# Overlapping the first layer's token-major "TC" projection with the initial layer norm and transposes, using an early weight load into a separate arena view

A Trainium2 kernel in raw Bass, reviewed for correctness before it was run.

## The reference

~~~python
import math
import jax, jax.numpy as jnp
from jax import lax
import numpy as np
D_MODEL = 1024
BATCH = 1
SEQ = 1024
DEPTH = 2
N_META = 16
BLK = 128
PAD_LEAD = BLK - N_META
D_MIX = 2 * D_MODEL
N_MIXERS = 4
D_GROUP = D_MIX // N_MIXERS
HEAD_DIM = 64
N_HG = D_GROUP // HEAD_DIM
FOX_HEADS = N_HG
MLA_HEADS = N_HG
MLA_NOPE = HEAD_DIM
MLA_ROPE = 32
MLA_V = HEAD_DIM
MLA_Q_RANK = D_MODEL // 4
MLA_KV_RANK = D_MODEL // 8
DSA_HEADS = N_HG
DSA_KV = 2
IDX_HEADS = 8
IDX_DIM = 64
TOPK_MAX = 256
SWA_HEADS = N_HG
SWA_KV = 2
WINDOW = 128
REL_BUCKETS = 32
REL_MAX_DIST = 128
ROPE_BASE = 10000.0
LN_EPS = 1e-5
RMS_EPS = 1e-6
NEG = -1e30
ALPHA = (2 * DEPTH) ** 0.25
BETA = (8 * DEPTH) ** -0.25
IN_COLS = (
    ('a_q', FOX_HEADS * HEAD_DIM), ('a_k', FOX_HEADS * HEAD_DIM), ('a_v', FOX_HEADS * HEAD_DIM),
    ('a_f', FOX_HEADS), ('a_g', D_GROUP),
    ('b_cq', MLA_Q_RANK), ('b_ckv', MLA_KV_RANK), ('b_kr', MLA_ROPE), ('b_g', D_GROUP),
    ('c_q', DSA_HEADS * HEAD_DIM), ('c_k', DSA_KV * HEAD_DIM), ('c_v', DSA_KV * HEAD_DIM),
    ('c_iq', IDX_HEADS * IDX_DIM), ('c_ik', IDX_DIM), ('c_iw', IDX_HEADS), ('c_g', D_GROUP),
    ('d_q', SWA_HEADS * HEAD_DIM), ('d_k', SWA_KV * HEAD_DIM), ('d_v', SWA_KV * HEAD_DIM), ('d_g', D_GROUP),
)
VALUE_COLS = ('a_v', 'c_v', 'd_v')
D_IN = sum(s for _, s in IN_COLS)
kernel_name = 'hymba_fox_mla_dsa_swa_deepnorm'
def split_cols(h):
    out = {}
    off = 0
    for name, size in IN_COLS:
        out[name] = h[..., off:off + size]
        off += size
    return out
def layer_norm(x, g, b):
    xf = x.astype(jnp.float32)
    mu = jnp.mean(xf, axis=-1, keepdims=True)
    var = jnp.mean(jnp.square(xf - mu), axis=-1, keepdims=True)
    y = (xf - mu) * lax.rsqrt(var + LN_EPS) * g.astype(jnp.float32) + b.astype(jnp.float32)
    return y.astype(x.dtype)
def rms_norm(x, g):
    xf = x.astype(jnp.float32)
    y = xf * lax.rsqrt(jnp.mean(jnp.square(xf), axis=-1, keepdims=True) + RMS_EPS) * g.astype(jnp.float32)
    return y.astype(x.dtype)
def rope(x, pos):
    half = x.shape[-1] // 2
    freqs = ROPE_BASE ** (-jnp.arange(half, dtype=jnp.float32) / half)
    ang = pos.astype(jnp.float32)[:, None] * freqs[None, :]
    cos = jnp.cos(ang)[:, None, :]
    sin = jnp.sin(ang)[:, None, :]
    x1 = x[..., :half].astype(jnp.float32)
    x2 = x[..., half:].astype(jnp.float32)
    return jnp.concatenate([x1 * cos - x2 * sin, x1 * sin + x2 * cos], axis=-1).astype(x.dtype)
def t5_bucket(dist):
    n = jnp.maximum(dist, 0)
    max_exact = REL_BUCKETS // 2
    nf = jnp.maximum(n, 1).astype(jnp.float32)
    large = max_exact + (jnp.log(nf / max_exact) / math.log(REL_MAX_DIST / max_exact)
                         * (REL_BUCKETS - max_exact)).astype(jnp.int32)
    large = jnp.minimum(large, REL_BUCKETS - 1)
    return jnp.where(n < max_exact, n, large)
def causal_dense_attention(q, k, v, key_valid, scale, decay=None):
    B, P, H, _ = q.shape
    dv = v.shape[-1]
    nb = P // BLK
    kpos = jnp.arange(P)
    def one_block(i):
        start = i * BLK
        qb = lax.dynamic_slice_in_dim(q, start, BLK, axis=1)
        tpos = start + jnp.arange(BLK)
        logits = jnp.einsum('bqhd,bkhd->bhqk', qb, k, preferred_element_type=jnp.float32) * scale
        if decay is not None:
            cq = lax.dynamic_slice_in_dim(decay, start, BLK, axis=2)
            logits = logits + cq[..., None] - decay[:, :, None, :]
        mask = (kpos[None, :] <= tpos[:, None]) & key_valid[None, :]
        probs = jax.nn.softmax(jnp.where(mask, logits, NEG), axis=-1)
        return jnp.einsum('bhqk,bkhd->bqhd', probs.astype(v.dtype), v)
    out = lax.map(one_block, jnp.arange(nb))
    return jnp.transpose(out, (1, 0, 2, 3, 4)).reshape(B, P, H * dv)
def mla_attention(c_q, c_kv, k_rope, g_q, g_kv, w_uq, w_ukv, pos, key_valid):
    B, P, _ = c_q.shape
    q = (rms_norm(c_q, g_q) @ w_uq).reshape(B, P, MLA_HEADS, MLA_NOPE + MLA_ROPE)
    q = jnp.concatenate([q[..., :MLA_NOPE], rope(q[..., MLA_NOPE:], pos)], axis=-1)
    kv = (rms_norm(c_kv, g_kv) @ w_ukv).reshape(B, P, MLA_HEADS, MLA_NOPE + MLA_V)
    k_pe = jnp.broadcast_to(rope(k_rope[:, :, None, :], pos), (B, P, MLA_HEADS, MLA_ROPE))
    k = jnp.concatenate([kv[..., :MLA_NOPE], k_pe], axis=-1)
    v = kv[..., MLA_NOPE:]
    return causal_dense_attention(q, k, v, key_valid, (MLA_NOPE + MLA_ROPE) ** -0.5)
def dsa_sparse_attention(q, k, v, iq, ik, iw, key_valid, rel_bias_c, top_k):
    B, P, G, R, d = q.shape
    nb = P // BLK
    kpos = jnp.arange(P)
    gather = jax.vmap(lambda arr, idx: arr[idx])
    def one_block(i):
        start = i * BLK
        tpos = start + jnp.arange(BLK)
        qb = lax.dynamic_slice_in_dim(q, start, BLK, axis=1)
        iqb = lax.dynamic_slice_in_dim(iq, start, BLK, axis=1)
        iwb = lax.dynamic_slice_in_dim(iw, start, BLK, axis=1)
        s = jnp.einsum('bqhd,bkd->bqhk', iqb, ik, preferred_element_type=jnp.float32) * IDX_DIM ** -0.5
        score = jnp.einsum('bqhk,bqh->bqk', jax.nn.relu(s), iwb.astype(jnp.float32)) * IDX_HEADS ** -0.5
        adm = (kpos[None, :] <= tpos[:, None]) & key_valid[None, :]
        score = jnp.where(adm[None], score, NEG)
        _, idx = lax.top_k(score, top_k)
        k_sel = gather(k, idx)
        v_sel = gather(v, idx)
        logits = jnp.einsum('bqgrd,bqkgd->bgrqk', qb, k_sel, preferred_element_type=jnp.float32) * d ** -0.5
        bias = rel_bias_c[t5_bucket(tpos[None, :, None] - idx)].astype(jnp.float32)
        bias = bias.reshape(B, BLK, top_k, G, R).transpose(0, 3, 4, 1, 2)
        sel_ok = (idx <= tpos[None, :, None]) & key_valid[idx]
        logits = jnp.where(sel_ok[:, None, None], logits + bias, NEG)
        probs = jax.nn.softmax(logits, axis=-1)
        return jnp.einsum('bgrqk,bqkgd->bqgrd', probs.astype(v.dtype), v_sel)
    out = lax.map(one_block, jnp.arange(nb))
    return jnp.transpose(out, (1, 0, 2, 3, 4, 5)).reshape(B, P, G * R * d)
def sliding_window_sink_attention(q, k, v, key_valid, rel_bias_d, sinks):
    B, P, G, R, d = q.shape
    nb = P // BLK
    qb = q.reshape(B, nb, BLK, G, R, d)
    kb = k.reshape(B, nb, BLK, G, d)
    vb = v.reshape(B, nb, BLK, G, d)
    zero = jnp.zeros_like(kb[:, :1])
    kk = jnp.concatenate([jnp.concatenate([zero, kb[:, :-1]], axis=1), kb], axis=2)
    vv = jnp.concatenate([jnp.concatenate([zero, vb[:, :-1]], axis=1), vb], axis=2)
    qi = jnp.arange(BLK)
    kj = jnp.arange(2 * BLK)
    dist = BLK + qi[:, None] - kj[None, :]
    kabs = (jnp.arange(nb)[:, None] - 1) * BLK + kj[None, :]
    kval = (kabs >= 0) & key_valid[jnp.clip(kabs, 0, P - 1)]
    mask = ((dist >= 0) & (dist < WINDOW))[None] & kval[:, None, :]
    bias = rel_bias_d[t5_bucket(dist)].astype(jnp.float32)
    bias = bias.reshape(BLK, 2 * BLK, G, R).transpose(2, 3, 0, 1)
    logits = jnp.einsum('bnqgrd,bnkgd->bngrqk', qb, kk, preferred_element_type=jnp.float32) * d ** -0.5 + bias
    logits = jnp.where(mask[None, :, None, None], logits, NEG)
    sink = sinks.astype(jnp.float32).reshape(G, R)[None, None, :, :, None, None]
    m = jnp.maximum(jnp.max(logits, axis=-1, keepdims=True), sink)
    e = jnp.exp(logits - m)
    probs = e / (jnp.sum(e, axis=-1, keepdims=True) + jnp.exp(sink - m))
    out = jnp.einsum('bngrqk,bnkgd->bnqgrd', probs.astype(v.dtype), vv)
    return out.reshape(B, P, G * R * d)
def hybrid_layer(x, pos, key_valid, rel_bias, top_k, w_in, b_f, g_q, g_kv, w_uq, w_ukv, sinks, w_out, ln_g, ln_b):
    B, P, _ = x.shape
    h = split_cols(x @ w_in)
    qa = h['a_q'].reshape(B, P, FOX_HEADS, HEAD_DIM)
    ka = h['a_k'].reshape(B, P, FOX_HEADS, HEAD_DIM)
    va = h['a_v'].reshape(B, P, FOX_HEADS, HEAD_DIM)
    logf = jax.nn.log_sigmoid(h['a_f'].astype(jnp.float32) + b_f.astype(jnp.float32))
    decay = jnp.transpose(jnp.cumsum(logf, axis=1), (0, 2, 1))
    out_a = causal_dense_attention(qa, ka, va, key_valid, HEAD_DIM ** -0.5, decay)
    out_b = mla_attention(h['b_cq'], h['b_ckv'], h['b_kr'], g_q, g_kv, w_uq, w_ukv, pos, key_valid)
    rc = DSA_HEADS // DSA_KV
    out_c = dsa_sparse_attention(
        h['c_q'].reshape(B, P, DSA_KV, rc, HEAD_DIM),
        h['c_k'].reshape(B, P, DSA_KV, HEAD_DIM),
        h['c_v'].reshape(B, P, DSA_KV, HEAD_DIM),
        h['c_iq'].reshape(B, P, IDX_HEADS, IDX_DIM), h['c_ik'], h['c_iw'],
        key_valid, rel_bias[:, :DSA_HEADS], top_k)
    rd = SWA_HEADS // SWA_KV
    out_d = sliding_window_sink_attention(
        h['d_q'].reshape(B, P, SWA_KV, rd, HEAD_DIM),
        h['d_k'].reshape(B, P, SWA_KV, HEAD_DIM),
        h['d_v'].reshape(B, P, SWA_KV, HEAD_DIM),
        key_valid, rel_bias[:, DSA_HEADS:], sinks)
    mixed = jnp.concatenate([
        out_a * jax.nn.silu(h['a_g']), out_b * jax.nn.silu(h['b_g']),
        out_c * jax.nn.silu(h['c_g']), out_d * jax.nn.silu(h['d_g'])], axis=-1)
    y = mixed @ w_out
    return layer_norm(ALPHA * x + y, ln_g, ln_b)
def setup_inputs(seed: int = 0) -> dict:
    key = jax.random.key(seed)
    ks = jax.random.split(key, 16)
    f32 = jnp.float32
    col_scale = jnp.asarray(np.concatenate(
        [np.full((s,), BETA if name in VALUE_COLS else 1.0, dtype=np.float32) for name, s in IN_COLS]))
    ukv_scale = jnp.concatenate([jnp.ones((MLA_HEADS, MLA_NOPE), f32),
                                 jnp.full((MLA_HEADS, MLA_V), BETA, f32)], axis=-1).reshape(-1)
    return {
        'x': jax.random.normal(ks[0], (BATCH, SEQ, D_MODEL), f32),
        'meta_tokens': jax.random.normal(ks[1], (N_META, D_MODEL), f32),
        'ln0_g': 1.0 + 0.02 * jax.random.normal(ks[2], (D_MODEL,), f32),
        'ln0_b': 0.02 * jax.random.normal(ks[3], (D_MODEL,), f32),
        'rel_bias': 0.5 * jax.random.normal(ks[4], (REL_BUCKETS, DSA_HEADS + SWA_HEADS), f32),
        'w_in': jax.random.normal(ks[5], (DEPTH, D_MODEL, D_IN), f32) * D_MODEL ** -0.5 * col_scale,
        'b_f': 1.0 + 0.1 * jax.random.normal(ks[6], (DEPTH, FOX_HEADS), f32),
        'mla_gq': 1.0 + 0.02 * jax.random.normal(ks[7], (DEPTH, MLA_Q_RANK), f32),
        'mla_gkv': 1.0 + 0.02 * jax.random.normal(ks[8], (DEPTH, MLA_KV_RANK), f32),
        'w_uq': jax.random.normal(ks[9], (DEPTH, MLA_Q_RANK, MLA_HEADS * (MLA_NOPE + MLA_ROPE)), f32) * MLA_Q_RANK ** -0.5,
        'w_ukv': jax.random.normal(ks[10], (DEPTH, MLA_KV_RANK, MLA_HEADS * (MLA_NOPE + MLA_V)), f32) * MLA_KV_RANK ** -0.5 * ukv_scale,
        'sinks': 0.5 * jax.random.normal(ks[11], (DEPTH, SWA_HEADS), f32),
        'w_out': jax.random.normal(ks[12], (DEPTH, D_MIX, D_MODEL), f32) * D_MIX ** -0.5 * BETA,
        'ln_g': 1.0 + 0.02 * jax.random.normal(ks[13], (DEPTH, D_MODEL), f32),
        'ln_b': 0.02 * jax.random.normal(ks[14], (DEPTH, D_MODEL), f32),
    }
def reference(x, meta_tokens, ln0_g, ln0_b, rel_bias, w_in, b_f, mla_gq, mla_gkv, w_uq, w_ukv, sinks, w_out, ln_g, ln_b):
    B, S, D = x.shape
    lead = jnp.concatenate([jnp.zeros((B, PAD_LEAD, D), x.dtype),
                            jnp.broadcast_to(meta_tokens[None].astype(x.dtype), (B, N_META, D))], axis=1)
    h = jnp.concatenate([lead, x], axis=1)
    P = h.shape[1]
    pos = jnp.arange(P) - PAD_LEAD
    key_valid = pos >= 0
    top_k = min(TOPK_MAX, S // 4)
    h = layer_norm(h, ln0_g, ln0_b)
    for l in range(DEPTH):
        h = hybrid_layer(h, pos, key_valid, rel_bias, top_k, w_in[l], b_f[l], mla_gq[l], mla_gkv[l],
                         w_uq[l], w_ukv[l], sinks[l], w_out[l], ln_g[l], ln_b[l])
    return h[:, BLK:]
_drawn_inputs = setup_inputs
def setup_inputs(seed=0):
    import zlib
    import numpy as np
    out = dict(_drawn_inputs(seed))
    spreads = {}
    factors = {'meta_tokens': 8.0,
     'ln0_g': 2.778,
     'ln0_b': 2.973,
     'rel_bias': 8.0,
     'b_f': 8.0,
     'mla_gq': 8.0,
     'mla_gkv': 8.0,
     'w_uq': 6.925,
     'w_ukv': 4.798,
     'sinks': 8.0}
    for name, (base, spread) in spreads.items():
        noise = np.random.default_rng([zlib.crc32(name.encode()), seed]).standard_normal(out[name].shape)
        drawn = base * np.exp(spread * noise) if base else spread * noise
        out[name] = __import__('jax').numpy.asarray(drawn.astype(out[name].dtype))
    for name, factor in factors.items():
        out[name] = (out[name] * factor).astype(out[name].dtype)
    return out
~~~

## The kernel before

This version passed the check below.

Parts that the change does not touch are left out, as marked.

~~~python
from contextlib import ExitStack
import concourse.bass as bass
from concourse import mybir
F32 = mybir.dt.float32
F32R = mybir.dt.float32r
BF16 = mybir.dt.bfloat16
ALU = mybir.AluOpType
ACT = mybir.ActivationFunctionType
AX = mybir.AxisListType
D_MODEL, SEQ, DEPTH = 1024, 1024, 2
N_META, BLK = 16, 128
PAD = BLK - N_META
NB = SEQ // BLK + 1
NPAD = NB * BLK
NTOK = NPAD - PAD
KT = D_MODEL // BLK
HD, NH = 64, 8
ROPE = 32
Q_RANK, KV_RANK = 256, 128
TOPK = 256
ALPHA = (2 * DEPTH) ** 0.25
LN_EPS, RMS_EPS = 1e-5, 1e-6
NEG = -1e30
TAKEN = -3e38
A_SCALE = HD ** -0.5
B_SCALE = (HD + ROPE) ** -0.5
IW_SCALE = NH ** -0.5
CHUNKS = [(0, 348), (348, 348), (696, 344)]
LAG = 2
ORDER = [8, 7, 0, 4, 3, 2, 1, 6, 5]
BANK = {8: 0, 7: 0, 0: 2, 4: 2, 3: 0, 2: 1, 1: 0, 6: 2, 5: 0}
MT_PER_LAYER = 40
LINE = 384
TOP_OPS = (NB - 2) * (TOPK // 4)
# ... lines 35 to 42 left out
    if br == "D":
        bank = ORDER.index(i) % 3
    elif br == "I":
        bank = {8: 0, 7: 0, 6: 2, 5: 0, 4: 2, 3: 0, 2: 1}[i]
    else:
        bank = BANK[i]
    return k0, n, nb, n // nb, bank
def key_slots(br, i):
    if br == "D":
        return [(0, 0)] if i == 0 else ([(i - 1, 9), (i, 7)] if i % 2 else [(i - 1, 7), (i, 8)])
    return [(k, 8 if (k == i and i and i % 2 == 0) else k) for k in range(i + 1)]
def pair_slots(br, a):
    if a == 0:
        return [(0, 0)]
    if br == "D":
        return [(2 * a - 2, 9), (2 * a - 1, 7), (2 * a, 8)]
    return [(k, k) for k in range(2 * a)] + [(2 * a, 8)]
class Plan:
    def __init__(self):
        self.items = []
        self.n = dict(pj=0, step=0, ix=0, tg=0, og=0, wt=0, ln=0, cum=0, ms=0, yy=0, pu=0, cn=0, pv=0, ds=0, pj_act=0, pj_dve=0, hi=0)
        self.bank_owner = [None] * 4
        self.row_owner = [None] * 3
        self.hunit = 0
        self.ring = 0
        self.parts = {}
        self.xt_end = {}
        for b in range(NB):
            self.layer_norm(-1, b)
            if b:
                self.x_transpose(-1, b - 1)
        self.x_transpose(-1, NB - 1)
        for l in range(DEPTH):
            self.layer(l)
    def add(self, kind, **kw):
        kw["kind"] = kind
        kw["upto"] = dict(self.n)
        self.items.append(kw)
        return kw
    def take(self, key, k=1):
        v = self.n[key]
        self.n[key] += k
        return v
    def banks(self, which, event):
        old = [self.bank_owner[b] for b in which if self.bank_owner[b]]
        for b in which:
            self.bank_owner[b] = event
        return latest(old)
    def row(self, event):
        r = self.take("pu") % 3
        old = self.row_owner[r]
        self.row_owner[r] = event
        return r, latest([old] if old else [])
    def pj_groups(self, count, by="act", bank=None):
        out = []
        for _ in range(count):
            g, k = self.take("pj"), self.take("pj_" + by)
            c = bank
            if bank is None:
                c = self.ring
                self.ring = (self.ring + 1) % 4
            out.append((g, c, self.banks([c], ("pj_" + by, k + 1)), k + 1))
        return out
    def mt(self, l, what, **kw):
        self.part(l, self.take("wt"), what, [0, 1, 2], **kw)
    def part(self, l, wt, what, chunks, bank=None, **kw):
        self.parts[wt] = self.parts.get(wt, 0) + len(chunks)
        self.add("mt", l=l, what=what, wt=wt, chunks=[CHUNKS[c] for c in chunks], last=self.parts[wt] == 3,
                 groups=self.pj_groups(len(chunks), "dve", bank),
                 hi=self.take("hi", len(chunks)) if what not in ("G", "KR") else None, **kw)
    def tm(self, l, what):
        for b in range(NB):
            self.add("tm", l=l, what=what, b=b, groups=self.pj_groups(1), cn=NB * l + b)
            if what == "TB" and b:
                self.add("ct", l=l, b=b - 1, cn=NB * l + b - 1, tg=self.take("tg"))
        if what == "TB":
            self.add("ct", l=l, b=NB - 1, cn=NB * l + NB - 1, tg=self.take("tg"))
    def ms(self, l, what):
        self.add("ms", l=l, what=what, ms=self.take("ms"))
    def layer_norm(self, l, b):
        ln = self.take("ln")
        self.add("ln", l=l, b=b, ln=ln, xprev=self.xt_end.get(ln - 2))
    def x_transpose(self, l, b):
        ln = (l + 1) * NB + b
        tg = self.take("tg", 2)
        self.xt_end[ln] = tg + 2
        self.add("xt", l=l, b=b, ln=ln, tg=tg)
    def layer(self, l):
        self.add("start", l=l)
        self.tm(l, "TC")
        cum = self.take("cum")
        self.add("cum", l=l, cum=cum, waits=self.banks([0, 1, 2], ("cum_free", cum + 1)))
        self.mt(l, "IK")
        self.mt(l, "IQ", p=0)
        for p in range(4):
            for e in range(2):
                for i in range(2, NB):
                    ix = self.take("ix")
                    k0, n, nb, w, bank = score_shape("I", i)
                    waits = self.banks(range(bank, bank + nb), ("relu_done", ix + 1))
                    row, rwaits = self.row(("acc_done", ix + 1))
                    self.add("ix", l=l, p=p, e=e, i=i, ix=ix, n=n, nb=nb, w=w, bank=bank, waits=waits,
                             row=row, rwaits=rwaits, first=(p == 0 and e == 0), last=(p == 3 and e == 1))
                    if e == 1 and i == 4 and p < 3:
                        self.mt(l, "IQ", p=p + 1)
        self.tm(l, "TA")
        self.ms(l, "A")
        self.pending, self.pv_next, self.rec_next = [], None, None
        self.mt(l, "AQK", h=0)
        for h in range(NH):
            self.head(l, "A", h)
        self.mt(l, "K", br="D")
        for h in range(NH):
            if h == 0:
                self.mt(l, "Q", br="D", p=0)
            self.head(l, "D", h)
        self.flush()
        self.tm(l, "TB")
        self.add("uw", l=l)
        self.ms(l, "B")
        self.tm(l, "VB")
        self.mt(l, "KR")
        for h in range(NH):
# ... lines 166 to 179 left out
        for b in range(first, NB):
            yy = self.take("yy")
            bank = 2 * (yy % 2)
            self.add("y", l=l, b=b, yy=yy, bank=bank, waits=self.banks([bank, bank + 1], ("y_free", yy + 1)),
                     first=(b == first))
            self.layer_norm(l, b)
# ... lines 186 to 189 left out
    def lagged(self):
        s = self.pending.pop(0)
        self.add("tp", **s)
        self.values()
        if s["i"] % 2 or s["i"] == 0:
            self.pv_next = s
    def values(self):
# ... lines 197 to 209 left out
    def head(self, l, br, h):
# ... lines 211 to 241 left out
        for i in ORDER:
# ... lines 243 to 250 left out
            og = self.n["og"]
            if i % 2 or i == 0:
                self.take("og")
            s = dict(l=l, br=br, h=h, i=i, step=step, k0=k0, n=n, nb=nb, w=w, bank=bank, waits=waits,
# ... lines 255 to 268 left out
    def k_latent(self, l, p, chunks, bank=None):
        self.add("kb", l=l, p=p, chunks=[CHUNKS[c] for c in chunks], groups=self.pj_groups(len(chunks), "act", bank))
    def q_latent(self, l, h, chunks, bank=None):
        self.add("qb", l=l, h=h, chunks=[CHUNKS[c] for c in chunks],
                 groups=self.pj_groups(len(chunks), "dve", bank))
def latest(events):
    out = {}
    for name, v in events:
        out[name] = max(out.get(name, 0), v)
    return sorted(out.items())
def build(nc, t_in, out):
    plan = Plan()
    items = plan.items
    resid = [nc.dram_tensor(f"resid{l}", (NTOK, D_MODEL), F32, kind="Internal").ap() for l in range(DEPTH)]
    mixed = [nc.dram_tensor(f"mixed{l}", (16, BLK, NTOK), F32, kind="Internal").ap() for l in range(DEPTH)]
    lines = nc.dram_tensor("lines", (2 * NH, LINE), F32, kind="Internal")
    ctx = ExitStack()
    with ctx:
        def sb(name, shape, dt=F32):
            return ctx.enter_context(nc.sbuf_tensor(name, shape, dt))
        def sem(name):
            return ctx.enter_context(nc.semaphore(name))
        nV, nVC, nPT, nP, nW = NB * 512, NB * 256, 2 * 10 * 256, 3 * NPAD, 2 * KT * BLK
        arena = sb("arena", [BLK, nV + nVC + nPT + nP + nW])
        o = 0
        v_tok = arena[:, o:o + nV].rearrange("p (b c) -> p b c", b=NB); o += nV
        vc_tok = arena[:, o:o + nVC].rearrange("p (b c) -> p b c", b=NB); o += nVC
        probs_t = arena[:, o:o + nPT].rearrange("p (g s q) -> p g s q", g=2, s=10); o += nPT
        probs = arena[:, o:o + nP].rearrange("p (r k) -> p r k", r=3); o += nP
        w_ring = arena[:, o:o + nW].rearrange("p (s k c) -> p s k c", s=2, k=KT); o += nW
        w_out = arena[:, 0:16 * D_MODEL].rearrange("p (k n) -> p k n", k=16)
        with nc.sbuf_tensor("qk", [BLK, 4 * NTOK], F32) as qk:
            pass
        q_t = [qk[:, e * NTOK:(e + 1) * NTOK] for e in range(2)]
        k_t = [qk[:, (2 + e) * NTOK:(3 + e) * NTOK] for e in range(2)]
        parts = sb("parts", [BLK, 6, NTOK], F32R)
        qs, k_hi, k_lo = parts[:, 0:2], parts[:, 2:4], parts[:, 4:6]
        mix_in = qk[:, 0:4096].rearrange("p (r k t) -> p r k t", r=2, k=16)
        vw = sb("vw", [BLK, KT * 512])
        u_q = vw[:, 0:2048].rearrange("p (k c) -> p k c", k=2)
        u_k = vw[:, 2048:2560]
        u_v = vw[:, 2560:3072]
        ln_g, ln_b = vw[:, 0:1024], vw[:, 1024:2048]
        z_sum = vw[:, 2048:4096].rearrange("p (r n) -> p r n", r=2)
        s_off = {}
        so = 0
        for i in range(2, NB):
            s_off[i] = so
            so += keys_of(i)
        score = sb("score", [BLK, so])
        res_in = score[:, 0:2048].rearrange("p (r n) -> p r n", r=2)
        x_new = score[:, 2048:4096].rearrange("p (r n) -> p r n", r=2)
        xT = sb("xT", [BLK, KT, NPAD])
        with nc.sbuf_tensor("cT", [BLK, 3, NPAD], F32) as cT:
            pass
        fox = sb("fox", [BLK, 3, NPAD], F32R)
        head_rows = fox[:, 1, 0:NH * BLK]
        decay = fox[:, 2]
# ... lines 327 to 331 left out
        rope_t = sb("rope_t", [BLK, NTOK])
        cn = gate[:, 0:2 * (Q_RANK + KV_RANK)].rearrange("p (r c) -> p r c", r=2)
        ident = sb("ident", [BLK, BLK])
        anti = sb("anti", [BLK, BLK], F32R)
# ... lines 336 to 366 left out
        ps_s = ctx.enter_context(nc.psum_tensor("ps_s", [BLK, 4, 512], F32))
        ps_t = ctx.enter_context(nc.psum_tensor("ps_t", [BLK, 2, 512], F32))
        ps_o = ctx.enter_context(nc.psum_tensor("ps_o", [BLK, 2, 512], F32))
        rtmp = sb("rtmp", [BLK, 348])
        anti_in = rtmp[:, 0:BLK]
        names = """pj_full pj_act pj_dve s_full relu_full relu_done acc_done max_done exp_done es_done
                   nrm_done t_full pv_done o_free y_full y_free cum_in cum_full cum_free cum_stored
                   ms_done mask_done ln_var ln_rs ln_done dve_chain pool_chain act_chain half_done gate_in
                   cn_raw cn_rs cn_done consts line_full line_ready line_stored lnp_ld fe_in fe_out top_step
                   zero_done small_done hi_done bias_done up_ld decay_hi decay_done""".split()
        S = {n: sem(n) for n in names}
# ... lines 378 to 383 left out
        x_st = [sem(f"x_st{i}") for i in range(2)]
        vw_ld = sem("vw_ld")
        wo_ld = [sem(f"wo_ld{i}") for i in range(4)]
        block = ctx.enter_context(nc.Block())
        def vw_need(l, what):
            return 16 * (6 * l + {"TC": 1, "TA": 2, "TB": 3, "VB": 6}[what])
        w_used, vw_used, head_end, head_of = {}, {}, {}, {}
        for it in items:
            if it["kind"] == "mt":
                w_used[it["wt"]] = it["groups"][-1][0] + 1
            if it["kind"] == "tm":
                vw_used[(it["l"], it["what"])] = it["groups"][-1][0] + 1
            if it["kind"] == "qb":
                vw_used[(it["l"], "U")] = it["groups"][-1][0] + 1
            if it["kind"] == "qk":
                if it["hu"] is not None:
                    head_end[it["hu"]] = it["step"] + 1
                    head_of[it["hu"]] = (it["l"], it["br"], it["h"])
        ct_end = {it["cn"]: it["tg"] + 1 for it in items if it["kind"] == "ct"}
        c_end = {it["l"]: it["step"] + 1 for it in items if it["kind"] == "qk" and it["br"] == "C"}
        gate_ready, at = {}, 0
        for it in items:
            if it["kind"] == "mt" and it["what"] == "G":
                at = it["groups"][-1][3]
            if it["kind"] == "pv":
                gate_ready[it["og"]] = at
# ... lines 410 to 412 left out
        for it in items:
            if it["kind"] in ("xt", "ct", "tp"):
                for tg in range(it["tg"], it["tg"] + {"xt": 2, "ct": 1}.get(it["kind"], it.get("ntg"))):
                    by_act.append((tg, tg % 2 == 0 or it.get("br") in ("A", "D")))
        by_act = [v for _, v in sorted(by_act)]
        def all_left(eng, n):
# ... lines 419 to 445 left out
        def _(sp):
            for dst, src in ((ident, "ident"), (anti_in, "anti"), (upper1, "upper1"), (rel, "rel_bias"),
                             (rope_t, "rope_t"), (bf, "b_f")):
                sp.dma_start(dst[:], t_in[src]).then_inc(S["consts"], 16)
            sp.dma_start(onehot, t_in["onehot"]).then_inc(S["consts"], 16)
            sp.dma_start(lmask, t_in["lmask"]).then_inc(S["consts"], 16)
            sp.dma_start(small[:, 0:24], t_in["small"]).then_inc(S["consts"], 16)
            sp.dma_start(head_row, t_in["head_row"]).then_inc(S["consts"], 16)
            def load_ln(l):
                sp.dma_start(ln_g, t_in["ln_g"][lnset(l)]).then_inc(S["lnp_ld"], 16)
                sp.dma_start(ln_b, t_in["ln_b"][lnset(l)]).then_inc(S["lnp_ld"], 16)
            def load_w_out(l, j):
                sp.dma_start(w_out[:, 4 * j:4 * j + 4, :], t_in["w_out"][l, :, 4 * j:4 * j + 4, :]
                             ).then_inc(wo_ld[j], 16)
            def store_lines():
# ... lines 461 to 464 left out
            def load_w(wt):
                if wt >= DEPTH * MT_PER_LAYER:
                    return
                if wt >= 2:
                    sp.wait_ge(S["pj_full"], w_used[wt - 2])
                sp.dma_start(w_ring[:, wt % 2], t_in["w_feat"][wt // MT_PER_LAYER, wt % MT_PER_LAYER]
                             ).then_inc(w_ld[wt % 2], 16)
            def load_hankel(hu):
                if hu >= 2 * DEPTH * NH:
                    return
                if hu:
                    sp.wait_ge(S["bias_done"], hu)
                l, br, h = head_of[hu]
                src = bass.AP(lines, ((0 if br == "C" else NH) + h) * LINE, [[1, BLK], [1, 256]])
                sp.dma_start(hankel[:], src).then_inc(h_ld, 16)
            load_ln(-1)
            x_dram = t_in["x"]
            store_lines()
            for it in items:
                kind, l = it["kind"], it["l"]
                if kind == "ln":
                    ln, b = it["ln"], it["b"]
                    M = ln_rows(b)
                    if l < 0:
                        if ln >= 2:
                            sp.wait_ge(S["ln_done"], ln - 1)
                        src = t_in["meta_tokens"] if b == 0 else x_dram[0, BLK * (b - 1):BLK * b, :]
                        sp.dma_start(res_in[0:M, ln % 2, :], src).then_inc(r_ld[ln % 2], 16)
                    done = [(ln - 1, b - 1)] if b > (1 if l == DEPTH - 1 else 0) else []
                    if b == NB - 1:
                        done.append((ln, b))
                    for n, c in done:
                        sp.wait_ge(S["ln_done"], n + 1)
                        M = ln_rows(c)
                        dst = resid[l + 1][tok0(c):tok0(c) + M, :] if l < DEPTH - 1 else out[0, BLK * (c - 1):BLK * c, :]
                        sp.dma_start(dst, x_new[0:M, n % 2, :]).then_inc(x_st[n % 2], 16)
                if kind == "start":
                    sp.wait_ge(S["ln_done"], it["upto"]["ln"])
                    sp.wait_ge(S["y_free"], it["upto"]["yy"]) if l > 0 else None
                    sp.dma_start(vw[:, 0:KT * 272], t_in["w_tc"][l]).then_inc(vw_ld, 16)
                    if l > 0:
                        sp.wait_ge(S["y_full"], it["upto"]["yy"])
                        sp.dma_start(upper1, t_in["upper1"]).then_inc(S["up_ld"], 16)
                    for j in range(2):
                        wt = it["upto"]["wt"] + j
                        sp.dma_start(w_ring[:, wt % 2], t_in["w_feat"][l, j]).then_inc(w_ld[wt % 2], 16)
                if kind == "cum":
                    sp.wait_ge(S["pj_full"], vw_used[(l, "TC")])
                    sp.dma_start(vw[:, 0:KT * 512], t_in["w_ta"][l]).then_inc(vw_ld, 16)
                if kind == "ms" and it["what"] == "A":
                    sp.wait_ge(S["ms_done"], it["ms"] + 1)
                    sp.wait_ge(S["pj_full"], vw_used[(l, "TA")])
                    sp.dma_start(vw[:, 0:KT * 384], t_in["w_tb"][l]).then_inc(vw_ld, 16)
                    if l == 0:
                        sp.wait_ge(S["line_stored"], 32)
                        load_hankel(0)
                if kind == "mt" and it["last"] and (it["wt"] % MT_PER_LAYER) < MT_PER_LAYER - 2:
                    load_w(it["wt"] + 2)
                if kind == "uw":
                    sp.wait_ge(S["pj_full"], vw_used[(l, "TB")])
                    sp.dma_start(vw[:, 0:2048], t_in["u_q"][l]).then_inc(vw_ld, 16)
                    sp.dma_start(u_k, t_in["u_k"][l]).then_inc(vw_ld, 16)
                    sp.dma_start(u_v, t_in["u_v"][l]).then_inc(vw_ld, 16)
                if kind == "pv":
                    og, a = it["og"], it["a"]
                    r0 = HD * (it["h"] % 2)
                    c0, w = (0, N_META) if a == 0 else (N_META + 256 * (a - 1), 256)
                    tile = "ABCD".index(it["br"]) * 4 + it["h"] // 2
# ... lines 533 to 537 left out
                if kind == "w0":
                    sp.wait_ge(S["pv_done"], it["upto"]["pv"])
                    load_w_out(l, 0)
                if kind == "wo":
                    sp.wait_ge(S["pv_done"], it["upto"]["pv"])
                    load_ln(l)
                    for j in range(2):
                        sp.wait_ge(mx_st[j], 16 * len([g for g in range(it["upto"]["og"]) if g % 2 == j]))
                    for j in range(2):
                        sp.wait_ge(x_st[j], 16 * len([n for n in range(it["upto"]["ln"]) if n % 2 == j]))
                if kind == "y":
                    yy, b, ln = it["yy"], it["b"], it["upto"]["ln"]
                    M = ln_rows(b)
                    if yy >= 2:
                        sp.wait_ge(S["y_full"], yy - 1)
                    sp.wait_ge(S["ln_done"], ln - 1)
                    sp.dma_start(mix_in[:, yy % 2, :, 0:M], mixed[l][:, :, tok0(b):tok0(b) + M]
                                 .rearrange("k p t -> p k t")).then_inc(mb_ld[yy % 2], 16)
                    sp.dma_start(res_in[0:M, ln % 2, :], resid[l][tok0(b):tok0(b) + M, :]).then_inc(r_ld[ln % 2], 16)
                    if it["first"]:
                        for j in range(1, 4):
                            load_w_out(l, j)
            for j in range(2):
                sp.wait_ge(x_st[j], 16 * len([n for n in range(plan.n["ln"]) if n % 2 == j]))
        @block.tensor
        def _(pe):
            pe.wait_ge(S["consts"], 16 * 10)
            pe.wait_ge(S["small_done"], 1)
            pe.matmul(ps_o[0:NH, 0, 0:LINE], rel[:, 0:NH], onehot[:, 0:LINE], start=True, stop=True)
            pe.matmul(ps_o[0:NH, 1, 0:LINE], rel[:, NH:2 * NH], onehot[:, LINE:2 * LINE],
                      start=True, stop=True).then_inc(S["line_full"], 1)
            for it in items:
                kind, l = it["kind"], it["l"]
                if kind == "xt":
                    M = ln_rows(it["b"])
                    pe.wait_ge(S["ln_done"], it["ln"] + 1)
                    for j in range(2):
                        tg = it["tg"] + j
                        bank_left(pe, tg)
                        for c in range(4):
                            k = 4 * j + c
                            mm = pe.transpose(ps_t[:, tg % 2, c * BLK:c * BLK + M],
                                              x_new[0:M, it["ln"] % 2, k * BLK:(k + 1) * BLK], ident[0:M, 0:M])
                        mm.then_inc(S["t_full"], 1)
                elif kind == "tm":
                    b, what = it["b"], it["what"]
                    g, bank, free, _ = it["groups"][0]
                    if b == 0:
                        pe.wait_ge(vw_ld, vw_need(l, what))
                        all_left(pe, it["upto"]["tg"])
                    waits(pe, free)
                    if what == "VB":
                        mm = pe.matmul(ps_s[:, bank, 0:512], cT[:, 2, b * BLK:(b + 1) * BLK], u_v,
                                       start=True, stop=True)
                    else:
                        n = {"TC": 272, "TA": 512, "TB": 384}[what]
                        wv = vw[:, 0:KT * n].rearrange("p (k n) -> p k n", k=KT)
                        for k in range(KT):
                            mm = pe.matmul(ps_s[:, bank, 0:n], xT[:, k, b * BLK:(b + 1) * BLK], wv[:, k, :],
                                           start=(k == 0), stop=(k == KT - 1))
                    mm.then_inc(S["pj_full"], 1)
                elif kind == "ct":
                    tg = it["tg"]
                    pe.wait_ge(S["cn_done"], it["cn"] + 1)
                    bank_left(pe, tg)
                    for j in range(3):
                        mm = pe.transpose(ps_t[:, tg % 2, j * BLK:(j + 1) * BLK],
                                          cn[:, it["cn"] % 2, j * BLK:(j + 1) * BLK], ident[:])
                    mm.then_inc(S["t_full"], 1)
                elif kind == "cum":
                    pe.wait_ge(S["cum_in"], it["cum"] + 1)
                    if l > 0:
                        pe.wait_ge(S["up_ld"], 16 * l)
                    waits(pe, it["waits"])
                    for c in range(3):
                        for b in range(3 * c + 3):
                            j = max(b - 3 * c, 0)
                            src = upper1[:, 0:(3 - j) * BLK] if b >= 3 * c else upper1[:, BLK:4 * BLK]
                            mm = pe.matmul(ps_s[0:NH, c, j * BLK:3 * BLK], f3[5][:, b, :], src,
                                           start=(b == 0), stop=True, skip_group_check=(b > 0))
                    mm.then_inc(S["cum_full"], 1)
                elif kind == "mt":
                    wt = it["wt"]
                    pe.wait_ge(w_ld[wt % 2], 16 * (wt // 2 + 1))
                    for (g, bank, free, _), (c0, w) in zip(it["groups"], it["chunks"]):
                        waits(pe, free)
                        for k in range(KT):
                            mm = pe.matmul(ps_s[:, bank, 0:w], w_ring[:, wt % 2, k, :],
                                           xT[:, k, PAD + c0:PAD + c0 + w], start=(k == 0), stop=(k == KT - 1))
                        mm.then_inc(S["pj_full"], 1)
                elif kind == "qb":
                    for (g, bank, free, _), (c0, w) in zip(it["groups"], it["chunks"]):
                        waits(pe, free)
                        for k in range(2):
# ... lines 632 to 634 left out
                elif kind == "kb":
                    for (g, bank, free, _), (c0, w) in zip(it["groups"], it["chunks"]):
                        waits(pe, free)
                        pe.matmul(ps_s[:, bank, 0:w], u_k[:, it["p"] * BLK:(it["p"] + 1) * BLK],
                                  cT[:, 2, PAD + c0:PAD + c0 + w], start=True, stop=True).then_inc(S["pj_full"], 1)
                elif kind == "ix":
                    i, w = it["i"], it["w"]
                    if i == 2:
                        waits(pe, [(n, it["upto"][n]) for n in ("pj_act", "pj_dve") if it["upto"][n]])
                    waits(pe, it["waits"])
                    q = parts[:, 4 * (it["p"] % 2) + it["e"], tok0(i):tok0(i) + BLK]
# ... lines 646 to 650 left out
                elif kind == "qk":
                    br, h, i, w, nb = it["br"], it["h"], it["i"], it["w"], it["nb"]
                    M, r0 = (N_META, PAD) if i == 0 else (BLK, 0)
                    if i == NB - 1:
                        waits(pe, [(n, it["upto"][n]) for n in ("pj_act", "pj_dve") if it["upto"][n]])
                        pe.wait_ge(S["ms_done"], it["upto"]["ms"])
                        if br == "A":
                            pe.wait_ge(S["decay_done"], l + 1)
# ... lines 659 to 671 left out
                    for c in range(nb):
# ... lines 673 to 677 left out
                        if c == nb - 1:
                            if br in "AB" or (br == "C" and i < 2):
                                extra.append((dst[:, w - min(w, M):w], ident_b[:, r0:r0 + M], tri_b[:, r0:BLK]))
                            if br in "CD":
# ... lines 682 to 691 left out
                elif kind == "tp":
                    M = ln_rows(it["i"])
# ... lines 694 to 718 left out
                elif kind == "y":
                    yy, bank = it["yy"], it["bank"]
                    M = ln_rows(it["b"])
                    pe.wait_ge(mb_ld[yy % 2], 16 * (yy // 2 + 1))
                    waits(pe, it["waits"])
                    for k in range(16):
                        if it["first"] and k % 4 == 0:
                            pe.wait_ge(wo_ld[k // 4], 16 * (l + 1))
                        for half in range(2):
                            mm = pe.matmul(ps_s[0:M, bank + half, :], mix_in[:, yy % 2, k, 0:M],
                                           w_out[:, k, half * 512:(half + 1) * 512],
                                           start=(k == 0), stop=(k == 15))
                    mm.then_inc(S["y_full"], 1)
        @block.scalar
        def _(act):
# ... lines 734 to 743 left out
            for it in order:
                kind, l = it["kind"], it["l"]
                if kind == "xt":
                    b = it["b"]
                    M = ln_rows(b)
                    for tg in (it["tg"], it["tg"] + 1):
                        if by_act[tg]:
# ... lines 751 to 753 left out
                            nc.scalar.activation(xT[:, k:k + 4, col0(b):col0(b) + M], src, ACT.Copy).then_inc(t_act, 1)
                elif kind == "tm":
                    b, what = it["b"], it["what"]
                    g, bank, _, nth = it["groups"][0]
                    act.wait_ge(S["pj_full"], g + 1)
                    if what == "TB" and b == 0 and it["upto"]["pv"]:
                        act.wait_ge(S["o_free"], it["upto"]["pv"])
                    if what == "TC":
                        nc.scalar.activation(vc_tok[:, b, :], ps_s[:, bank, 0:256], ACT.Copy)
# ... lines 763 to 795 left out
                elif kind == "mt":
                    what = it["what"]
                    for (g, bank, _, nth), (c0, w) in zip(it["groups"], it["chunks"]):
# ... lines 799 to 819 left out
                        elif what == "G":
                            if it["upto"]["pv"]:
                                act.wait_ge(S["o_free"], it["upto"]["pv"])
                            a = nc.scalar.activation(gate[:, cs], ps, ACT.Tanh, scale=0.5)
                            done = S["gate_in"]
# ... lines 825 to 844 left out
                elif kind == "qk":
                    br, i, step = it["br"], it["i"], it["step"]
                    M = ln_rows(i)
# ... lines 848 to 858 left out
                elif kind == "tp":
                    i, og = it["i"], it["og"]
                    M = ln_rows(i)
                    c0 = BLK if (i and i % 2 == 0) else 0
                    if og >= 2:
                        act.wait_ge(S["pv_done"], og - 1)
                    act.wait_ge(S["ms_done"], it["upto"]["ms"])
                    for j in range(it["ntg"]):
                        tg = it["tg"] + j
# ... lines 868 to 875 left out
        def _(dve):
# ... lines 877 to 913 left out
            for it in items:
                kind, l = it["kind"], it["l"]
                if kind == "ln":
# ... lines 917 to 924 left out
                    if l >= 0:
                        dve.wait_ge(S["y_full"], it["upto"]["yy"])
                        bank = 2 * ((it["upto"]["yy"] - 1) % 2)
                        z = z_sum[0:M, r, :]
                        dve.scalar_tensor_tensor(z, res_in[0:M, r, :], ALPHA,
                                                 ps_s[0:M, bank:bank + 2, :].rearrange("p a b -> p (a b)"),
                                                 ALU.mult, ALU.add).then_inc(S["y_free"], 1)
                        dve.wait_ge(S["y_free"], it["upto"]["yy"])
                    for j in range(2):
                        st = dve.bn_stats(stats[0:M, r, 6 * j:6 * j + 6], z[:, 512 * j:512 * (j + 1)])
# ... lines 935 to 943 left out
                    link(dve.tensor_tensor(xn, xn, ln_g[0:M, :], ALU.mult))
                    dve.tensor_tensor(xn, xn, ln_b[0:M, :], ALU.add).then_inc(S["ln_done"], 1)
                elif kind == "cum":
                    dve.wait_ge(S["pj_act"], it["upto"]["pj_act"])
                    dve.tensor_scalar(iws, fz[:, :, NH:2 * NH], IW_SCALE, None, ALU.mult)
                    link(dve.tensor_tensor(f3[0], fz[:, :, 0:NH], bf[:, 72 * l:72 * (l + 1)]
# ... lines 950 to 970 left out
                elif kind == "ix":
# ... lines 972 to 976 left out
                    if it["first"]:
                        if i == 2:
                            for j in range(2):
                                dve.wait_ge(x_st[j], 16 * len([m for m in range(it["upto"]["ln"]) if m % 2 == j]))
                            dve.wait_ge(S["t_full"], it["upto"]["tg"])
                        dve.tensor_scalar(sc, src, w, None, ALU.mult).then_inc(S["acc_done"], 1)
                    else:
# ... lines 984 to 1038 left out
                elif kind == "xt":
                    b = it["b"]
                    M = ln_rows(b)
# ... lines 1042 to 1047 left out
                elif kind == "tp":
                    i, og = it["i"], it["og"]
                    M = ln_rows(i)
                    c0 = BLK if (i and i % 2 == 0) else 0
                    groups = [j for j in range(it["ntg"]) if not by_act[it["tg"] + j]]
                    if groups:
                        if og >= 2:
                            dve.wait_ge(S["pv_done"], og - 1)
                        dve.wait_ge(S["ms_done"], it["upto"]["ms"])
                    for j in groups:
                        tg = it["tg"] + j
# ... lines 1059 to 1077 left out
                elif kind == "qk":
                    br, step = it["br"], it["step"]
                    M = ln_rows(it["i"])
# ... lines 1081 to 1093 left out
                elif kind == "rec":
                    step = it["step"]
                    M = ln_rows(it["i"])
# ... lines 1097 to 1117 left out
        def _(pool):
# ... lines 1119 to 1136 left out
            for it in items:
# ... lines 1138 to 1145 left out
                elif kind == "tm" and it["what"] == "TB":
                    r = it["cn"] % 2
                    pool.wait_ge(S["pj_act"], it["groups"][0][3])
                    if it["cn"] >= 2:
                        pool.wait_ge(S["cn_done"], it["cn"] - 1)
                    link(nc.gpsimd.tensor_scalar(crs[:, r, 0:1], cstat[:, r, 0:1], 1.0 / Q_RANK, RMS_EPS,
                                                 ALU.mult, ALU.add))
# ... lines 1153 to 1155 left out
                    nc.gpsimd.tensor_tensor(crs[:, r, 1:2], crs[:, r, 1:2], halfneg, ALU.pow).then_inc(S["cn_rs"], 1)
                    pool.wait_ge(S["cn_rs"], it["cn"] + 1)
                elif kind == "cum":
                    pool.wait_ge(S["line_stored"], 32)
# ... lines 1160 to 1170 left out
                elif kind == "ms":
                    what = it["what"]
                    if what == "A":
                        pool.wait_ge(S["relu_full"], it["upto"]["ix"])
                        pool.wait_ge(S["relu_done"], it["upto"]["ix"])
                        link(nc.gpsimd.memset(probs[:, :, 0:PAD], 0.0))
                        link(nc.gpsimd.memset(probs_t[:, :, 8, 0:BLK], 0.0))
                        nc.gpsimd.memset(probs_t[:, :, 9, BLK:2 * BLK], 0.0).then_inc(S["ms_done"], 1)
                    else:
                        pool.wait_ge(S["s_full"], it["upto"]["step"])
                        for t in (q_t[0], q_t[1], k_t[0]):
                            link(nc.gpsimd.memset(t[96:BLK, :], 0.0))
# ... lines 1183 to 1220 left out
def kernel(**inputs):
# ... lines 1222 to 1225 left out
    L = DEPTH
# ... lines 1227 to 1254 left out
    arrays["head_row"] = np.tile(np.eye(32, NH, dtype=f32), (BLK // 32, 1)) * (np.arange(BLK) < 64)[:, None].astype(f32)
# ... lines 1256 to 1274 left out
    t_in = {k[3:]: nc.dram_tensor(k, v.shape, mybir.dt.from_np(v.dtype), kind="ExternalInput").ap()
            for k, v in arrays.items()}
    out = nc.dram_tensor("out", (1, SEQ, D_MODEL), F32, kind="ExternalOutput").ap()
# ... lines 1278 to 1281 left out
~~~

## The change

The first layer's token-major projection used to wait until all nine initial layer norms were done, because its weights load over `ln_g` and `ln_b` in `vw`. The change places that one weight set in `w_first`, a view of the `probs_t` part of the arena that is idle so early, and emits `start` before the first layer norm. Each TC block is then issued right after its own block has been transposed, so PE and ScalarE work alongside the layer norm pipeline. Layer 1 keeps the old sequence.

~~~diff
--- before.py
+++ after.py
@@ -66,13 +66,18 @@
         self.hunit = 0
         self.ring = 0
         self.parts = {}
         self.xt_end = {}
+        self.add("start", l=0)
         for b in range(NB):
             self.layer_norm(-1, b)
+            if b >= 2:
+                self.token_block(0, "TC", b - 2)
             if b:
                 self.x_transpose(-1, b - 1)
+        self.token_block(0, "TC", NB - 2)
         self.x_transpose(-1, NB - 1)
+        self.token_block(0, "TC", NB - 1)
         for l in range(DEPTH):
             self.layer(l)
     def add(self, kind, **kw):
         kw["kind"] = kind
@@ -109,11 +114,13 @@
         self.parts[wt] = self.parts.get(wt, 0) + len(chunks)
         self.add("mt", l=l, what=what, wt=wt, chunks=[CHUNKS[c] for c in chunks], last=self.parts[wt] == 3,
                  groups=self.pj_groups(len(chunks), "dve", bank),
                  hi=self.take("hi", len(chunks)) if what not in ("G", "KR") else None, **kw)
+    def token_block(self, l, what, b):
+        self.add("tm", l=l, what=what, b=b, groups=self.pj_groups(1), cn=NB * l + b)
     def tm(self, l, what):
         for b in range(NB):
-            self.add("tm", l=l, what=what, b=b, groups=self.pj_groups(1), cn=NB * l + b)
+            self.token_block(l, what, b)
             if what == "TB" and b:
                 self.add("ct", l=l, b=b - 1, cn=NB * l + b - 1, tg=self.take("tg"))
         if what == "TB":
             self.add("ct", l=l, b=NB - 1, cn=NB * l + NB - 1, tg=self.take("tg"))
@@ -127,10 +134,11 @@
         tg = self.take("tg", 2)
         self.xt_end[ln] = tg + 2
         self.add("xt", l=l, b=b, ln=ln, tg=tg)
     def layer(self, l):
-        self.add("start", l=l)
-        self.tm(l, "TC")
+        if l:
+            self.add("start", l=l)
+            self.tm(l, "TC")
         cum = self.take("cum")
         self.add("cum", l=l, cum=cum, waits=self.banks([0, 1, 2], ("cum_free", cum + 1)))
         self.mt(l, "IK")
         self.mt(l, "IQ", p=0)
@@ -295,8 +303,9 @@
         vc_tok = arena[:, o:o + nVC].rearrange("p (b c) -> p b c", b=NB); o += nVC
         probs_t = arena[:, o:o + nPT].rearrange("p (g s q) -> p g s q", g=2, s=10); o += nPT
         probs = arena[:, o:o + nP].rearrange("p (r k) -> p r k", r=3); o += nP
         w_ring = arena[:, o:o + nW].rearrange("p (s k c) -> p s k c", s=2, k=KT); o += nW
+        w_first = arena[:, nV + nVC:nV + nVC + KT * 272]
         w_out = arena[:, 0:16 * D_MODEL].rearrange("p (k n) -> p k n", k=16)
         with nc.sbuf_tensor("qk", [BLK, 4 * NTOK], F32) as qk:
             pass
         q_t = [qk[:, e * NTOK:(e + 1) * NTOK] for e in range(2)]
@@ -498,12 +507,14 @@
                         M = ln_rows(c)
                         dst = resid[l + 1][tok0(c):tok0(c) + M, :] if l < DEPTH - 1 else out[0, BLK * (c - 1):BLK * c, :]
                         sp.dma_start(dst, x_new[0:M, n % 2, :]).then_inc(x_st[n % 2], 16)
                 if kind == "start":
-                    sp.wait_ge(S["ln_done"], it["upto"]["ln"])
-                    sp.wait_ge(S["y_free"], it["upto"]["yy"]) if l > 0 else None
-                    sp.dma_start(vw[:, 0:KT * 272], t_in["w_tc"][l]).then_inc(vw_ld, 16)
-                    if l > 0:
+                    if l == 0:
+                        sp.dma_start(w_first, t_in["w_tc"][l]).then_inc(vw_ld, 16)
+                    else:
+                        sp.wait_ge(S["ln_done"], it["upto"]["ln"])
+                        sp.wait_ge(S["y_free"], it["upto"]["yy"])
+                        sp.dma_start(vw[:, 0:KT * 272], t_in["w_tc"][l]).then_inc(vw_ld, 16)
                         sp.wait_ge(S["y_full"], it["upto"]["yy"])
                         sp.dma_start(upper1, t_in["upper1"]).then_inc(S["up_ld"], 16)
                     for j in range(2):
                         wt = it["upto"]["wt"] + j
@@ -583,16 +594,17 @@
                     b, what = it["b"], it["what"]
                     g, bank, free, _ = it["groups"][0]
                     if b == 0:
                         pe.wait_ge(vw_ld, vw_need(l, what))
+                    if b == 0 or (l == 0 and what == "TC"):
                         all_left(pe, it["upto"]["tg"])
                     waits(pe, free)
                     if what == "VB":
                         mm = pe.matmul(ps_s[:, bank, 0:512], cT[:, 2, b * BLK:(b + 1) * BLK], u_v,
                                        start=True, stop=True)
                     else:
                         n = {"TC": 272, "TA": 512, "TB": 384}[what]
-                        wv = vw[:, 0:KT * n].rearrange("p (k n) -> p k n", k=KT)
+                        wv = (w_first if l == 0 and what == "TC" else vw[:, 0:KT * n]).rearrange("p (k n) -> p k n", k=KT)
                         for k in range(KT):
                             mm = pe.matmul(ps_s[:, bank, 0:n], xT[:, k, b * BLK:(b + 1) * BLK], wv[:, k, :],
                                            start=(k == 0), stop=(k == KT - 1))
                     mm.then_inc(S["pj_full"], 1)
~~~

## The check

The check is the build for the chip, then a run in the instruction-level simulator with its race detector on. The run must end, and the outputs must be finite and agree with the reference within bounds. The ways it can end:

A. it passes
B. a data race: two accesses to the same memory (SBUF, PSUM or DRAM) that nothing orders, a PSUM bank conflict among them
C. a semaphore race: a wait that different increments can meet, or an increment or clear that is not ordered with a wait and can change what the wait sees
D. deadlock or hang: instructions wait on each other for ever, whether the build finds the cycle, the simulator stops, or the run times out
E. NaN or inf turns up in an output or on the way
F. wrong values: finite, but they differ from the reference by more than the check allows
G. a read of memory that was never written or still holds another tile's data, or an access out of bounds
H. the build refuses the kernel: no space, an operand or instruction that the hardware rules do not allow, or a check of the builder such as low-precision accumulation
I. the chip stops the program with an error

## The review, before the run

**Plan order and counters.** The items now run start, ln0, ln1, xt0, ln2, TC0, xt1, ln3, TC1, …, ln8, TC6, xt7, TC7, xt8, TC8. TC takes only `pj` and `pj_act`, and nothing took those earlier. Its groups are still g = 0..8 on banks 0,1,2,3,0,1,2,3,0. `tg`, `ln`, `wt` and `cn` numbers do not move. `xt_end.get(ln - 2)` is still filled before use, since xt0 precedes ln2.

**xT, written by ScalarE and VectorE, read by PE.** The new `if b == 0 or (l == 0 and what == "TC")` calls `all_left(pe, it["upto"]["tg"])` for every block.
- TC0 sees tg = 2, TC1 sees 4, TC7 sees 16 and TC8 sees 18, so each waits for exactly its own block.
- In the other direction, the evacuation of xt(b+1) waits on `t_full` from transposes that PE issues after TC(b).
- The pad columns of block 0 are zeroed in code not shown. The old TC0 had no explicit wait for that zeroing either, so its order must come through a preamble or the transpose chain. The wait for xt0 remains.

**w_first.** It spans arena offsets 6912 to 9088, and `probs_t` spans 6912 to 12032. It touches neither `vc_tok` (ends at 6912), nor `probs` (starts at 12032), nor `w_ring` (starts at 15488).
- The load adds 16 to `vw_ld`, and TC0 waits for `vw_need(0,"TC")` = 16. The next load on that semaphore waits for `pj_full` of TC8, so no other DMA can satisfy the wait.
- The first known overwriter is the Pool memset `probs_t[:, :, 8, 0:BLK]`, which covers columns 2048..2175 of the view. It follows `relu_full` and `relu_done` for all ix steps, which PE runs after TC.
- Shape is `KT*272` = 2176 columns, fp32, the same split as before.

**vw after the removed `ln_done` wait.** The next writer is `w_ta` at `cum`, after `vw_used[(0,"TC")]` = 9. TC8 follows xt8, which waited for `ln_done` ≥ 9, so all reads of `ln_g` and `ln_b` are done by then.

**w_ring.** The first two loads now happen at the head with `upto["wt"]` = 0. They use separate slots, are counted on `w_ld[0]` and `w_ld[1]`, and later refills still wait on `w_used`. Layer 1 keeps the `y_full` wait that `w_out` needs.

**ScalarE during the norm.** It now writes `vc_tok` and the forget and index-weight columns while layer norms run. `vc_tok` is disjoint from `res_in`, `x_new` and `vw`. `fz` cannot sensibly lie in `vw`, which `w_ta` may overwrite before the cum step reads it. The wait for `x_st` at the first ix step indicates that `score` is not reused earlier.

**Deadlock.** PE runs xt0, TC0, xt1; ScalarE evacuates in the same visible sequence. VectorE runs ln0, ln1, xt0, ln2 and needs no TC for any of these. TC0 needs only xt0 evacuated and the weight DMA, which SP issues before the x loads. Bank reuse at TC4 waits for `pj_act` ≥ 1, already reachable. The hidden construction of `order` on ScalarE is a small risk.

**PSUM and numerics.** TC uses `ps_s` and transposes use `ps_t`, with the existing release waits. Each sum has the same operands and order.

**Least trusted place.** It is the hidden storage of `upper1`. It must share memory, since layer 1 reloads it after `y_full`, and it is read at `cum`. If it lay in the first 2176 columns of `probs_t`, the weights would overwrite it. It is used as a two-dimensional 512-column slice, which suits `v_tok[:, 0, :]`, a row of `probs`, or `qk` better. Skipping `v_tok` for `w_first` also fits that reading. The line staging is unlikely to be there: Pool waits for `line_stored` at `cum`, not at the `probs_t` memset.

Chances: A 0.87, B 0.05, C 0.01, D 0.02, E 0.01, F 0.02, G 0.01, H 0.01, I 0.00.

Forecast: A

## The result

The version passed the check.

## Which parts matter

Each of these was run through the same check:

- the change without its part at lines 502 to 505 (from `sp.wait_ge(S["ln_done"], it["upto"]["ln"])`) of the kernel before: failed with a data race ("RaceCondition: Single-core race (core 0) / WRITE(vw) without proper synchronization with prior op WRITE(vw) that updates lnp_ld to 16, but this WRITE only waited on lnp_ld >= 0. Both are SDMA packets (numbered per (queue, engine) ring, over the whole run, in the order their producers registered them): prior is packets on HWDGE queue of SP (qSPDynamicHW) engines 0,1,2,3,4,5,6,7,8,9,10,11,12,13,14,15 (#10 on engine 0); current is packets on HWDGE queue of SP (qSPDynamicHW) engines 0,1,2,3,4,5,6,7,8,9,10,11,12,13,14,15 (#14 on engine 0): same ring (engine 0")

## Why

**Where the early weights land.** This is the place a run decides. `load_ln(-1)` puts `ln_g` and `ln_b` in `vw[:, 0:1024]` and `vw[:, 1024:2048]` before SP walks the items, and the initial norms read them. The TC weights need 2176 columns, so in `vw` they would cover both.

The old `sp.wait_ge(S["ln_done"], it["upto"]["ln"])` asked for all nine norms only because `start` came after them. `add` stores `kw["upto"] = dict(self.n)`, so with `start` first the same line asks for `ln_done` ≥ 0 and holds nothing.

The run with the old `start` body kept shows this: a race, "WRITE(vw) without proper synchronization with prior op WRITE(vw) that updates lnp_ld to 16", where the later write "only waited on lnp_ld >= 0". The prior write is the `ln_g` load. Both packets are on one SP queue and one ring, and that did not order them.

A literal wait for 9 would be no cure. SP would stop at `start`, ahead of the `ln` items whose x loads let VectorE reach 9 (not run).

**The new home is idle.** `w_first` covers arena columns 6912 to 9088. `vc_tok` ends at 6912, `probs` starts at 12032 and `w_ring` at 15488. Within `probs_t` the view takes slots 0 to 7 and the first half of slot 8 of group 0.

The first later writer in the lines shown is the Pool memset of `probs_t[:, :, 8, 0:BLK]`, which falls on the view's last 128 columns. It waits for `relu_full` and `relu_done` over all 56 index steps of layer 0. PE issues those steps after every TC matmul.

**The weights have landed.** The load is the first increment of `vw_ld`, and `vw_need(0, "TC")` is 16. The next increment comes from `w_ta`, which waits for `pj_full` ≥ 9, after the last TC block.

**vw is free for w_ta.** The `start` item of layer 0 has no `ln_done` wait any more, but SP still waits for `ln_done` ≥ 9 at the last initial `ln` item, where it stores the last block to `resid`, and it reaches `cum` after that. A second order comes through PE: the last TC block follows the last transpose, which waited for `ln_done` ≥ 9. VectorE has then finished with `ln_g` and `ln_b`. Moving the last `token_block` ahead of the last `x_transpose` would lose the second order, not the first (not run).

**xT per block.** `if b == 0 or (l == 0 and what == "TC")` makes every early block call `all_left` with its own count: 2 for block 0, 4 for block 1, up to 18 for block 8. The old code needed one call because all transposes came first. Keeping the call at block 0 only would wait for 2 and leave block 1 without its explicit wait for the evacuation of its `xT` columns (not run).

**Counts and banks.** Groups 0 to 8 on `pj` and `pj_act` keep their numbers, because nothing took either counter before them in either version. TC writes `ps_s` and the transposes write `ps_t`, so interleaving adds no shared bank.

**Not settled.** Only one part was left out in a run. The storage of `upper1` and `fz`, the body of `all_left`, the zeroing of the pad columns and ScalarE's `order` lie in lines left out. The pass shows that they did not fail, not which line orders them. Whether the overlap saves time is not shown.

## On a chip

No chip run is shown, so correctness there and any gain in time are both open. The Trainium skill, "PSUM — Partial Sum Buffer", says that engines collide when they access the same bank and quadrant at once; the TC matmuls and the transposes use the separate tensors `ps_s` and `ps_t`, and the bank waits printed in the code are what a chip run would also rely on.

## The review in hindsight

The forecast was right. Two steps decided it. One was the arithmetic on `w_first`, with the memset of slot 8 named as its first later writer and tied to `relu_full` and `relu_done`. The other was the chain for `vw`: "TC8 follows xt8, which waited for `ln_done` ≥ 9". Counting `upto["tg"]` as 2, 4, 16 and 18 answered the `xT` question as far as the printed code allows.

One gap: the review followed the orders that replace the removed wait, but did not say what that wait would be worth at the new position. Since `add` copies `self.n`, it would be `ln_done` ≥ 0. The left-out run turned on exactly this, so separate storage was a necessity and not only a convenience. A second gap: the review did not name SP's own wait for `ln_done` ≥ 9 at the last initial `ln` item, which orders `w_ta` after the norms without the PE chain.

The least trusted place, the storage of `upper1`, was argued from its shape because its lines are left out. The pass shows no clash with `w_first`, but does not show where `upper1` lies.

## What to carry to other kernels

When a plan records wait counts from running counters, moving an item can change any wait it carries; recompute each one at the new position, since a count of 0 protects nothing. If data loaded early shares storage with data still in use, give it storage that is idle then, and name the first later writer and its wait. Two DMAs that write the same bytes are not ordered by sharing a queue and ring, as the left-out run shows and the Trainium skill, "DMA: Bandwidth & Descriptors", states. When a batch loop is split into per-block steps, check for each single wait at its first trip whether it stood for every block's producer; if it did, each block whose producer no other wait already covers must get a wait with that block's own count, as the `xT` wait did here while the `vw_ld` wait stayed single.
